# A change to a kernel

A Trainium2 kernel in raw Bass. Each change is traced through the code before it is run; then its result is given, and at the end why.

## The inputs

From the reference program:

~~~python
D_MODEL = 1024
BATCH = 1
SEQ = 256
DEPTH = 2
D_MIX = D_MODEL
HEAD_DIM = 64
N_Q_HEADS = 8
N_KV_HEADS = 2
GQA_GROUP = N_Q_HEADS // N_KV_HEADS
D_ATTN = N_Q_HEADS * HEAD_DIM
D_KV = N_KV_HEADS * HEAD_DIM
WINDOW = 128
ATT_BLOCK = 128
N_BUCKETS = 32
MAX_DISTANCE = 128
D_CONV = D_MIX // 4
CONV_WIDTH = 3
D_SGU = D_MIX // 4
SGU_GROUPS = 4
SGU_GROUP_DIM = D_SGU // SGU_GROUPS
SGU_CHUNK = 128
IN_SPLITS = (D_ATTN, D_KV, D_KV, D_CONV, D_CONV, D_CONV, D_SGU, D_SGU)
D_IN = D_ATTN + 2 * D_KV + 3 * D_CONV + 2 * D_SGU
PEER_HEADS = 8
PEER_TOPK = 16
N_KEYS = 128
N_EXPERTS = N_KEYS * N_KEYS
PEER_QDIM = 256
PEER_HALF = PEER_QDIM // 2
PEER_TOKEN_BLOCK = 128
EPS = 1e-6
NEG_INF = -1e30
CHUNK = 64
N_MIXERS = 2
N_GLA_LAYERS = (DEPTH + 1) // 2
N_LRU_LAYERS = DEPTH // 2
GLA_HEADS = 4
GLA_DK = D_MODEL // 2 // GLA_HEADS
GLA_DV = D_MODEL // GLA_HEADS
GLA_QK = GLA_HEADS * GLA_DK
GLA_VD = GLA_HEADS * GLA_DV
GLA_GATE_RANK = 16
GLA_GATE_TAU = 16.0
LRU_WIDTH = D_MODEL
def setup_inputs(seed=0):
    out = dict(first_inputs(seed))
    for name, value in second_inputs(seed + 1).items():
        if name != "x":
            out[name + "_2"] = value
    return out
def setup_inputs(seed=0):
    import zlib
    import numpy as np
    out = dict(_drawn_inputs(seed))
    spreads = {}
    factors = {'norm2_g': 3.172,
     'q_norm_g': 4.447,
     'k_norm_g': 3.824,
     'attn_sink': 12.035,
     'sgu_b': 13.806,
     'lru_b_r_2': 30.224,
     'lru_b_i_2': 8.0,
     'gla_b_gate_2': 3.655,
     'gla_norm_g_2': 3.745}
    for name, (base, spread) in spreads.items():
        noise = np.random.default_rng([zlib.crc32(name.encode()), seed]).standard_normal(out[name].shape)
        drawn = base * np.exp(spread * noise) if base else spread * noise
        out[name] = __import__('jax').numpy.asarray(drawn.astype(out[name].dtype))
    for name, factor in factors.items():
        out[name] = (out[name] * factor).astype(out[name].dtype)
    return out
~~~

## The kernel

This version passes the check below. Parts that the changes do not touch are left out, as marked.

~~~python
from contextlib import ExitStack
import numpy as np
import concourse.bass as bass
from concourse import mybir
P = 128
D = 1024
KT = D // P
T = 256
TB = T // P
DEPTH = 2
LAYERS = 2 * DEPTH
EPS = 1e-6
# ... lines 13 to 21 left out
BUCKETS, MAX_DIST = 32, 128
PH, TOPK, NKEYS = 8, 16, 128
EXPERTS, FE = 16, 512
GH, GDK, GDV, CHUNK, GRANK = 4, 128, 256, 64, 16
CONV2 = 4
SLOT = 16 * P
# ... lines 28 to 33 left out
ADA_SLOTS = ADA_PARTS * KT
EXP_SLOTS = 6
CAP = 64
LANE = 32
OVER = 12
PAIRS = EXPERTS // 2
TILES = PAIRS + OVER * LANE // P
PLACES = TILES * P
OWN = EXPERTS * EXP_SLOTS
EXTRA = OVER * EXP_SLOTS
LOADS = OWN + EXTRA
NS = 14
# ... lines 46 to 48 left out
SIDE = (2, 3, 4, 5)
BATCHES = (TILES + 1) // 2
def _tile_plan():
    n = 0
    at = [{} for _ in range(TILES)]
# ... lines 54 to 58 left out
    batch.append(take(4))
    at[0]["back"], = take(1)
    for p in range(TILES):
        (at[p]["gate"],), (at[p]["up"],), (at[p]["turn"],) = take(1), take(1), take(1)
        if p % 2 and p + 1 < TILES:
            batch.append(take(4))
        if p + 1 < TILES:
            at[p + 1]["back"], = take(1)
# ... lines 67 to 132 left out
def sums_before(l):
    return sum(len(added(n)) for n in range(l))
# ... lines 135 to 148 left out
COLS = {}
# ... lines 150 to 163 left out
ROOM = 24576
# ... lines 165 to 168 left out
SLOT_AT = tuple(("wide", 2048 * i) for i in range(7)) + tuple(("arena", 2048 * i) for i in (4, 5, 6, 0, 1, 2, 3))
ROWS = (TOP, TOP, TOP + 4096, TOP + 6144)
L1 = dict(bias=0, sgw=2048, qk=2560, v=3840, suv=4096, cb=5120, cc=5632, z=6144, yc=6660, kT=7172,
          vn=7428, lg=12288, pp=14336, pT=16384, qT=19456, ya=20480, ys=21504, sq2=22016, sq3=22528,
          rc=23552, tmp=23808)
FIRST_CONST = 2560
GLA_CONST = 512 + 256 + 512 + 128
# ... lines 176 to 185 stand in the diff
    return dict(gate=u + q["gate"], up=u + q["up"], turn=u + q["turn"], back=u + q["back"],
                down=tuple(u + d for d in q["down"]))
def batch_units(l, q):
    return tuple(UNIT_OF["tiles", l] + i for i in BATCH_AT[q])
def batch_tiles(q):
    return min(2 * q, TILES - 2)
def tile_loads(p):
    if p < PAIRS:
        return [(2 * EXP_SLOTS * p + 2 * s, 2 * EXP_SLOTS * p + 2 * s + 1) for s in range(EXP_SLOTS)]
    return [tuple(OWN + 4 * EXP_SLOTS * (p - PAIRS) + 4 * s + j for j in range(4)) for s in range(EXP_SLOTS)]
def x_count(i):
    return sum(4 if n % 2 else 6 if n <= 2 * DEPTH else 8 for n in range(1, i + 1))
def pair_count(i, s):
# ... lines 199 to 210 stand in the diff
            return ctx.enter_context(nc.sbuf_tensor(name, shape, dt))
        def sem(name):
            return ctx.enter_context(nc.semaphore(name))
        ring = sb("ring", [P, RING, SLOT])
        wide = sb("wide", [P, WIDE])
        keys_sb = sb("keys_sb", [P, 2 * PH, P])
        xT = sb("xT", [P, KT, T])
        with ExitStack() as brief:
            arena = brief.enter_context(nc.sbuf_tensor("arena", [P, ROOM], F32))
# ... lines 220 to 228 left out
        count = sb("count", [P, OVER * LANE])
        before = sb("before", [P, P])
        zeros = sb("zeros", [P, 512], BF16)
        extra_of = sb("extra_of", [P, 2 * OVER], U32)
# ... lines 233 to 256 left out
        acc = [accs[:, 512 * i:512 * (i + 1)] for i in range(4)]
        slot_landed = [sem(f"slot_landed{i}") for i in range(RING)]
        slot_read = [sem(f"slot_read{i}") for i in range(RING)]
        first_landed = [sem(f"first_landed{i}") for i in range(ADA_FIRST)]
        ada_landed = [sem(f"ada_landed{i}") for i in range(ADA_RING)]
# ... lines 262 to 268 stand in the diff
        tok_hi_ready, tok_lo_ready, o_hi_ready, ident_ready = (
            sem("tok_hi_ready"), sem("tok_lo_ready"), sem("o_hi_ready"), sem("ident_ready"))
        unit_full = [sem(f"unit_full{i}") for i in range(BANKS)]
        unit_taken = [sem(f"unit_taken{i}") for i in range(BANKS)]
        dve_step, act_step, pool_step = sem("dve_step"), sem("act_step"), sem("pool_step")
# ... lines 274 to 286 left out
        m_ready = sem("m_ready")
# ... lines 288 to 300 left out
        def room(at, *shape):
            n = int(np.prod(shape))
            v = arena[:, at:at + n]
            if len(shape) == 2:
                v = v.rearrange("p (a b) -> p a b", b=shape[1])
            elif len(shape) == 3:
                v = v.rearrange("p (a b c) -> p a b c", b=shape[1], c=shape[2])
            return v
        def exact(at, *shape):
            n = int(np.prod(shape))
            v = arena_r[:, at:at + n]
            return v.rearrange("p (a b) -> p a b", b=shape[1]) if len(shape) == 2 else v
        def spread(a, axis, shape):
            return a.unsqueeze(axis).broadcast_to(shape)
# ... lines 315 to 323 left out
        class Steps:
# ... lines 325 to 329 left out
            def sync(self, back=0):
                self.eng.wait_ge(self.sem, self.base + (self.n - back))
# ... lines 332 to 347 left out
        def ada_piece(i):
            if i == ADA_FIRST - 1:
                return arena[:, ADA_EXTRA_AT:ADA_EXTRA_AT + SLOT]
            at = (i if i < ADA_FIRST else (i - ADA_FIRST) % ADA_RING) * SLOT
            return wide[:, at:at + SLOT]
        def ada_free(i):
            return ada_read[i if i < ADA_FIRST else (i - ADA_FIRST) % ADA_RING]
        ada_sums = wide[:, ADA_RING * SLOT:(ADA_RING + 1) * SLOT]
        def ada_bank(l, part):
            return acc[3 if l == 1 and part == 0 else part]
# ... lines 358 to 361 left out
            return 16 * (i // PICKS * len(range(at, PICKS, NS)) + i % PICKS // NS + 1)
        def side_slot(h):
            where, at = SLOT_AT[NS - len(SIDE) + SIDE.index(h)]
            return arena[:, at:at + SLOT]
        def row_slot(i):
# ... lines 367 to 376 stand in the diff
            sp.dma_start(cols[:, :], small).then_inc(cols_landed, 16)
            sp.dma_start(xT[:, :, :], x.rearrange("(k p) t -> p k t", p=P)).then_inc(x_landed, 16)
            for i in range(ADA_FIRST):
                sp.dma_start(ada_piece(i), ada[i]).then_inc(first_landed[i], 16)
            def load(n):
                if n >= RING:
                    sp.wait_ge(slot_read[n % RING], n // RING)
                sp.dma_start(ring[:, n % RING, :], w[n]).then_inc(slot_landed[n % RING], 16)
            def extra_loads(l):
                sp.wait_ge(table_ready, l - DEPTH + 1)
                for p in range(PAIRS, TILES):
                    lanes = []
                    for j in range(4):
                        b = 4 * (p - PAIRS) + j
                        lanes.append((sp.value_load(extra_of[0:1, b:b + 1], min_val=0, max_val=EXPERTS - 1),
# ... lines 392 to 400 stand in the diff
                for n in range(done, end):
                    at = n - SLOT_OF["out", l] - RING
                    if l < DEPTH and 0 <= at < 2:
                        sp.wait_ge(m_ready, l + 1)
                        for i in range(2 * at, 2 * at + 2):
                            sp.dma_start(side_slot(SIDE[i]), side[l, i]).then_inc(side_landed[i], 16)
# ... lines 407 to 413 left out
            for s in range(4):
                sp.wait_ge(h_ready, 2 * LAYERS * KT + 2 * s + 2)
                sp.dma_start(out.rearrange("(k p) t -> p k t", p=P)[:, 2 * s:2 * s + 2, :],
                             hT[:, 2 * s:2 * s + 2, :]).then_inc(stored, 16)
            sp.wait_ge(stored, 16 * 4)
        @block.gpsimd
        def _(pool):
# ... lines 421 to 425 left out
                    pool.dma_start(ada_piece(i), ada[i]).then_inc(
                        ada_landed[(i - ADA_FIRST) % ADA_RING], 16)
            def expert_loads(l):
                for i in range(after_of(l) - ADA_RING, after_of(l)):
# ... lines 430 to 436 stand in the diff
                            b, c = divmod(n, 2)
                            u = UNIT_OF["tokens", l] + n
                            pool.wait_ge(tok_hi_ready, 2 * TB * (l - DEPTH) + n + 1)
                            wait_taken(pool, u)
                            cut = slice(c * 512, (c + 1) * 512)
# ... lines 442 to 449 stand in the diff
                    pool.dma_start(exp_slot(l, i), experts[l - DEPTH, 2 * p + half, s]).then_inc(exp_landed[at], 16)
            def gathers(l):
                for n in range(HB):
                    pool.wait_ge(idx_ready, HB * l + n + 1)
                    for k in range(TOPK):
# ... lines 455 to 460 left out
                        pool.indirect_dma_start(row_slot(i), None, rows[l], bass.IndirectOffsetOnAxis(
# ... lines 462 to 465 left out
            steps(g.iota(count[:, :], pattern=[[1, OVER * LANE]], base=1, channel_multiplier=0,
# ... lines 467 to 501 left out
            pool.dma_start(arena[:, 0:FIRST_CONST], first_const[0]).then_inc(const_landed, 16)
# ... lines 503 to 505 left out
            pool.dma_start(keys_sb[:, :, :], keys[0]).then_inc(keys_landed, 16)
            for l in range(LAYERS):
                if l:
                    pool.wait_ge(x_ready, x_count(2 * l))
                if 0 < l < DEPTH:
                    pool.dma_start(arena[:, 0:FIRST_CONST], first_const[l]).then_inc(const_landed, 16)
                    pool.dma_start(keys_sb[:, :, :], keys[l]).then_inc(keys_landed, 16)
                elif l == DEPTH:
                    pool.dma_start(arena[:, 0:GLA_CONST], gla_const).then_inc(const_landed, 16)
# ... lines 515 to 525 left out
        def _(pe):
# ... lines 527 to 530 left out
            def slot_mms(n, mms, ends=(), after=True, fresh=()):
                wait_slot(pe, n)
                ends = dict(ends)
                for i, (o, a, b, start, stop) in enumerate(mms):
# ... lines 535 to 573 left out
            def transposes(u, srcs):
                open_bank(u)
                for i, a in enumerate(srcs):
# ... lines 577 to 588 left out
            def ada_slots(n):
# ... lines 590 to 592 left out
                for i in todo:
                    l, part, k = i // ADA_SLOTS, i % ADA_SLOTS // KT, i % KT
# ... lines 595 to 599 left out
                    for g in range(4):
                        ins = mm(ada_bank(l, part)[32 * g:32 * g + 32, :],
                                 cact[:, l // DEPTH, k:k + 1].broadcast_to([P, 32]),
# ... lines 603 to 605 left out
            def sum_added(l, j):
                which, part = added(l)[j]
                pe.wait_ge(ada_added, KT * (sums_before(l) + j + 1))
                for g in range(4):
                    ins = mm(ada_bank(which, part)[32 * g:32 * g + 32, :], one[:, 0:1].broadcast_to([P, 32]),
# ... lines 611 to 613 left out
            def mod_cols(u, at, which):
                l, part = which[-1]
                pe.wait_ge(ada_row, ADA_PARTS * l + part + 1)
                open_bank(u)
                for i in range(len(which)):
                    for c in range(4):
                        row = arena[:, at + i * 512 + c * P:at + i * 512 + (c + 1) * P]
# ... lines 621 to 623 left out
            def out_proj(l):
                pe.wait_ge(m_ready, l + 1)
# ... lines 626 to 629 left out
            def first_mixer(l):
# ... lines 631 to 652 left out
                for b in range(TB):
# ... lines 654 to 656 left out
                    for c in range(HEADS // per):
                        open_bank(u)
                        for h in range(per):
                            j, i = divmod(c * per + h, 4)
# ... lines 661 to 724 left out
            def scores_of(l, h, blocks=range(TB)):
# ... lines 726 to 728 left out
                for i, b in enumerate(blocks):
                    for j in range(2):
                        ins = mm(bank(u)[:, i * T + j * P:i * T + (j + 1) * P],
                                 queries[:, h % 4, j * T + b * P:j * T + (b + 1) * P], keys_sb[:, 2 * h + j, :],
# ... lines 733 to 736 left out
            def weigh(l, n, g):
# ... lines 738 to 741 left out
                for k in range(first, first + size):
                    i = TOPK * n + k
                    last = n % PH == PH - 1 and k == TOPK - 1
                    for half in range(2):
                        ins = mm(o[:, half * 512:(half + 1) * 512], diag[:, i % (2 * GROUP), :],
                                 row_slot(PICKS * l + i)[:, D + half * 512:D + (half + 1) * 512],
                                 start=n % PH + k == 0, stop=last)
                        if last and half == 0:
# ... lines 750 to 789 left out
            def gla(l):
# ... lines 791 to 800 left out
                alr = arena[0:GRANK, L2["alr"]:L2["alr"] + T]
                u = UNIT_OF["z", l]
                for b in range(TB):
                    open_bank(u + b)
                    mm(bank(u + b)[:, :], alr[:, b * P:(b + 1) * P],
                       arena[0:GRANK, L2["wgu"]:L2["wgu"] + 512], start=True, stop=True).then_inc(
# ... lines 807 to 885 left out
            def moe(l):
                u = UNIT_OF["router", l]
                at, _ = COLS["rw"]
# ... lines 889 to 903 left out
                open_bank(u)
                for first, (o, b) in (((before, 0), (0, 0)), ((ones, 0), (16, 0)), ((before, 1), (16, 1)),
                                      ((ones, 0), (32, 0)), ((ones, 1), (32, 1))):
                    a, half = first
# ... lines 908 to 915 stand in the diff
                h = arena[:, MOE["act"]:MOE["act"] + 512]
                os = exact(MOE["o_hi"], D), exact(MOE["o_lo"], D)
                def place(q):
                    at = batch_tiles(q) * P
                    for c, u in enumerate(batch_units(l, q)):
                        open_bank(u)
                        for j in range(2):
                            k = 2 * c + j
                            for b in range(TB):
                                for part, tok in enumerate(toks):
                                    ins = mm(bank(u)[:, j * T:(j + 1) * T], tok[:, b, k * P:(k + 1) * P],
                                             to[:, b, at:at + 2 * P], start=b + part == 0, stop=b + part == TB)
                        ins.then_inc(unit_full[u % BANKS], 1)
                def turn_back(p):
                    u = tile_units(l, p)["back"]
                    open_bank(u)
                    for b in range(TB):
                        mm(bank(u)[:, b * P:(b + 1) * P], to[:, b, p * P:(p + 1) * P], ident_r[:, :],
                           start=True, stop=True)
                    for b in range(TB):
                        ins = mm(bank(u)[:, T:T + 1], back[:, b, p * P:(p + 1) * P], one[:, :],
                                 start=b == 0, stop=b == TB - 1)
# ... lines 938 to 945 stand in the diff
                        ins.then_inc(exp_read[exp_at(l, held.pop())], 1)
                def lanes_mm(o, act, loads, c, start, stop, last):
                    n = P // len(loads)
                    for j, i in enumerate(loads):
                        ins = mm(o[j * n:(j + 1) * n, :], act[:, j * n:(j + 1) * n],
                                 exp_slot(l, i)[:, c * 512:(c + 1) * 512], start=start, stop=stop,
                                 skip_group_check=True)
                        if c == j == 0:
                            release(ins)
                        if last and j < len(loads) - 1:
                            ins.then_inc(exp_read[exp_at(l, i)], 1)
                    if last and not stop:
                        ins.then_inc(exp_read[exp_at(l, loads[-1])], 1)
                    elif last:
# ... lines 960 to 966 stand in the diff
                    for name, first in (("gate", 0), ("up", 2)):
                        u = q[name]
                        open_bank(u)
                        for s in range(2):
                            wait_loads(loads[first + s])
                            for k in range(4):
                                ins = lanes_mm(bank(u), hs[:, 4 * s + k, half:half + P], loads[first + s], k, s + k == 0,
# ... lines 974 to 980 stand in the diff
                        wait_loads(loads[4 + c])
                        for k in range(4):
                            ins = lanes_mm(bank(u), aT[:, k, :], loads[4 + c], k, k == 0, k == 3, k == 3)
                        ins.then_inc(unit_full[u % BANKS], 1)
                def add(p):
                    q = tile_units(l, p)
                    bT = exact(MOE["bT"] + p % 2 * T, T)
                    for u in (q["back"], *q["down"]):
                        wait_taken(pe, u)
                    for d in range(KT):
                        for part, o in enumerate(os):
                            ins = mm(acc[d // 2][:, (d % 2) * T:(d % 2 + 1) * T], o[:, d * P:(d + 1) * P], bT,
                                     start=False, stop=p == TILES - 1 and part == 1, skip_group_check=True)
                            if d + part == 0:
                                release(ins)
# ... lines 996 to 1004 stand in the diff
                    mm(acc[b][:, :], zeros[:, 0:P], zeros[:, :], start=True, stop=False, skip_group_check=True)
                for p in range(TILES):
                    q = tile_units(l, p)
                    hidden(p)
                    if p:
# ... lines 1010 to 1016 stand in the diff
                    if p + 1 < TILES:
                        turn_back(p + 1)
                    down(p)
                add(TILES - 1)
# ... lines 1021 to 1034 left out
        def _(act):
# ... lines 1036 to 1064 left out
            def take_rows(at, which):
                for i, (l, part) in enumerate(which):
                    owner = [n for n in range(LAYERS) if (l, part) in added(n)]
                    if owner:
                        act.wait_ge(ada_summed, sums_before(owner[0]) + added(owner[0]).index((l, part)) + 1)
                    else:
                        last = ADA_SLOTS * l + KT * (part + 1) - 1
                        act.wait_ge(ada_free(last), 1 if last < ADA_FIRST else ada_uses(last))
                    af(arena[:, at + i * 512:at + (i + 1) * 512], ada_bank(l, part)[:, :],
                       ACT.Copy).then_inc(ada_row, 1)
            def first_mixer(l):
# ... lines 1076 to 1088 left out
                for i, name in enumerate(("cb", "cc")):
# ... lines 1090 to 1196 left out
            def gla(l):
# ... lines 1198 to 1203 left out
                take(u, arena[0:GRANK, L2["alr"]:L2["alr"] + T], bank(u)[0:GRANK, 0:T])
# ... lines 1205 to 1260 left out
            def moe(l):
# ... lines 1262 to 1264 left out
                tok_hi, hs, aT = exact(MOE["tok_hi"], TB, D), room(MOE["hs"], KT, 2 * P), room(MOE["aT"], 4, P)
                si = arena[:, MOE["si"]:MOE["si"] + 512]
                o_hi = exact(MOE["o_hi"], D)
                for b in range(TB):
                    for c in range(2):
                        u = UNIT_OF["tokens", l] + 2 * b + c
                        wait_full(act, u)
                        af(tok_hi[:, b, c * 512:(c + 1) * 512], bank(u)[:, :], ACT.Copy).then_inc(tok_hi_ready, 1)
                        take(u, room(MOE["hs"], TB, D)[:, b, c * 512:(c + 1) * 512], bank(u)[:, :])
                def take_places(q):
                    for c, u in enumerate(batch_units(l, q)):
                        o, i = hs[:, 2 * c:2 * c + 2, :], bank(u)[:, :].rearrange("p (a b) -> p a b", b=T)
# ... lines 1277 to 1279 left out
                def take_back(p):
                    u = tile_units(l, p)["back"]
# ... lines 1282 to 1284 left out
                    take(u, exact(MOE["bT"] + p % 2 * T, T), bank(u)[:, 0:T])
                take_places(0)
                take_back(0)
                for p in range(TILES):
                    q = tile_units(l, p)
# ... lines 1290 to 1295 left out
                    for c, u in enumerate(q["down"]):
                        wait_full(act, u)
                        af(o_hi[:, c * 512:(c + 1) * 512], bank(u)[:, :], ACT.Copy).then_inc(o_hi_ready, 1)
# ... lines 1299 to 1313 left out
        def _(dve):
            v = nc.vector
            steps = Steps(dve, dve_step)
            ts, tt, stt = v.tensor_scalar, v.tensor_tensor, v.scalar_tensor_tensor
            def took(ins, u):
                ins.then_inc(unit_taken[u % BANKS], 1)
            def gain_of(i, l, g):
                mod = mods_of[:, l % 2, :]
                steps(stt(gains_of[:, l % 2, i, :], mod[:, 8 + 24 * i:16 + 24 * i], 1.0, col((g, l)),
                          ALU.add, ALU.mult))
                steps.sync()
            def take_mods(u, which):
                wait_full(dve, u)
                for i, (l, part) in enumerate(which):
                    at = COLS["b_ada", l][0] + 16 * part
# ... lines 1329 to 1335 left out
            def add_piece(l, j, k):
                which, part = added(l)[j]
# ... lines 1338 to 1343 left out
                if k == 0:
                    dve.wait_ge(c_ready, 1)
                    ts(ada_sums, ada_piece(i), w, None, ALU.mult).then_inc(ada_added, 1)
                else:
                    dve.wait_ge(ada_added, KT * (sums_before(l) + j) + k)
                    stt(ada_sums, ada_piece(i), w, ada_sums, ALU.mult, ALU.add).then_inc(ada_added, 1)
# ... lines 1350 to 1359 left out
            def norm(i):
# ... lines 1361 to 1367 left out
                for k in range(KT):
                    g = gain[:, k:k + 1] if i < 2 * LAYERS else col("final_g", k)
                    stt(hT[:, k, :], xT[:, k, :], g, rstd[:, :], ALU.mult, ALU.mult).then_inc(
# ... lines 1371 to 1389 left out
            def first_mixer(l):
# ... lines 1391 to 1426 left out
                tt(q3, q3, spread(rs, 2, [P, 20, HD]), ALU.mult).then_inc(qk_ready, 1)
# ... lines 1428 to 1430 left out
                tt(vn3, vn3, spread(st[:, 2, 0:8], 2, [P, 8, 64]), ALU.mult).then_inc(vn_ready, 1)
# ... lines 1432 to 1462 left out
                for b in range(TB):
# ... lines 1464 to 1480 left out
                    ts(st[:, 3, 8 * b:8 * b + 8], top, -1.0, None, ALU.mult).then_inc(lg_ready, 1)
# ... lines 1482 to 1529 left out
                tt(ys, ys, spread(st[:, 1, 20:22], 2, [P, TB, 256]), ALU.mult).then_inc(ys_ready, 1)
# ... lines 1531 to 1533 left out
                tt(ya, ya, spread(st[:, 1, 24:26], 2, [P, TB, 512]), ALU.mult).then_inc(ya_ready, 1)
# ... lines 1535 to 1549 left out
                v.memset(psr[:, 14:15], 0.0).then_inc(m_ready, 1)
            def best(l, n):
# ... lines 1552 to 1571 left out
                steps(tt(c3, top[0].unsqueeze(2).broadcast_to([P, TOPK, TOPK]),
                         top[1].unsqueeze(1).broadcast_to([P, TOPK, TOPK]), ALU.add))
# ... lines 1574 to 1585 left out
                ts(gate[:, n, :], bv[:, :], bv[:, 0:1], None, ALU.subtract).then_inc(best_ready, 1)
                steps.sync()
                steps(ts(bp[:, 1, :], bp[:, 0, :], 4, None, ALU.logical_shift_right))
                steps(ts(bp[:, 2, :], bp[:, 0, :], TOPK - 1, None, ALU.bitwise_and))
# ... lines 1590 to 1592 left out
                eq = arena[:, EQ:EQ + 512].rearrange("p (s k a) -> p s k a", s=2, k=TOPK)
                steps(tt(eq, iota[:, :].unsqueeze(1).broadcast_to([P, 2 * TOPK, TOPK]).rearrange(
                    "p (s k) a -> p s k a", s=2), bf[:, :, :].unsqueeze(3).broadcast_to([P, 2, TOPK, TOPK]),
                    ALU.is_equal))
                steps.sync()
                steps(tt(eq, eq, tf[:, 0:2, :].unsqueeze(2).broadcast_to([P, 2, TOPK, TOPK]), ALU.mult))
# ... lines 1599 to 1602 left out
                stt(idx[:, n, :], pick[:, 0, :], float(NKEYS), pick[:, 1, :], ALU.mult, ALU.add).then_inc(
                    idx_ready, 1)
            def gate_of(l, n):
# ... lines 1606 to 1608 left out
                ts(gate[:, n, :], gate[:, n, :], gate_sum[:, n:n + 1], None, ALU.mult).then_inc(gate_ready, 1)
# ... lines 1610 to 1627 left out
            def take_picked(l, b):
                for c in range(2):
                    u = UNIT_OF["picked", l] + 2 * b + c
                    wait_full(dve, u)
                    for j in range(4):
                        d = 4 * c + j
                        o = xT[:, d, b * P:(b + 1) * P]
                        ins = stt(o, bank(u)[:, j * P:(j + 1) * P], mods_of[:, l % 2, 40 + d:41 + d], o,
# ... lines 1636 to 1663 left out
            def gla(l):
# ... lines 1665 to 1674 left out
                stt(e, zz, -1.0, zz, ALU.mult, ALU.max).then_inc(z_ready, 1)
                steps(ts(zz, zz, 0.0, None, ALU.min))
# ... lines 1677 to 1685 left out
                steps(tt(gs, gs, spread(room(L2["ng"], GDV), 1, [P, TB * GH, GDV]), ALU.mult))
# ... lines 1687 to 1695 left out
                for c in range(T // CHUNK):
                    if c >= 2:
                        dve.wait_ge(o_full, c - 1)
                    for a in range(2):
# ... lines 1700 to 1704 left out
                        else:
                            for h in range(2 * a, 2 * a + 2):
                                ins = stt(S[:, c % 2, h, :], S[:, (c - 1) % 2, h, :],
# ... lines 1708 to 1731 left out
                tt(o3, o3, spread(rs, 2, [P, 8, GDV]), ALU.mult).then_inc(o_ready, 1)
# ... lines 1733 to 1739 left out
                v.memset(psr[:, 14:15], 0.0).then_inc(m_ready, 1)
            def lru(l):
                lam, s, s2, p = col("lam"), st[:, 2, 0:8], st[:, 2, 8:16], st[:, 2, 16:24]
                stt(st[:, 0, 8:16], lam, -1.0, lam, ALU.mult, ALU.max).then_inc(lam_abs, 1)
# ... lines 1744 to 1746 left out
                steps(ts(s, st[:, 0, 0:8], 2.0, None, ALU.add))
# ... lines 1748 to 1754 left out
                steps(ts(p, s2, 1.0 / 15, 1.0 / 13, ALU.mult, ALU.add))
                for n in (11, 9, 7, 5, 3, 1):
# ... lines 1757 to 1759 left out
                    steps(ts(p, p, 1.0 / n, None, ALU.add))
                steps.sync()
                steps(tt(p, p, s, ALU.mult))
                steps(ts(s2, lam, -1.0, 0.0, ALU.mult, ALU.max))
                steps.sync()
                steps(stt(p, p, 2.0, s2, ALU.mult, ALU.add))
                steps.sync()
                ts(st[:, 1, 0:8], p, -8.0, None, ALU.mult).then_inc(lam_ready, 1)
                xc = room(L3["xc"], KT, T)
                for i in range(4):
                    wait_taken(dve, UNIT_OF["lru_x", l] + i)
                    for j in range(CONV2):
                        for k in range(2 * i, 2 * i + 2):
                            w_j = col("lcw", 8 * j + k)
                            if j == 0:
                                steps(ts(xc[:, k, :], xp[:, k, 0:T], w_j, col("lcb", k), ALU.mult, ALU.add))
                                continue
                            steps.sync(1)
                            ins = stt(xc[:, k, :], xp[:, k, j:j + T], w_j, xc[:, k, :], ALU.mult, ALU.add)
# ... lines 1779 to 1783 left out
                b_, hs = room(L3["b"], KT, T), room(L3["hs"], KT, T)
# ... lines 1785 to 1791 left out
                steps(stt(m, m, 1.0, t, ALU.add, ALU.mult))
                steps.sync()
                ts(m, m, -1.0, 1e-34, ALU.mult, ALU.max).then_inc(m_sq, 1)
# ... lines 1795 to 1798 left out
                for k in range(KT):
                    steps(v.tensor_tensor_scan(hs[:, k, :], a3[:, k, :], b_[:, k, :], 0.0, ALU.mult, ALU.add))
# ... lines 1801 to 1803 left out
                tt(mT, hs, room(L3["gate"], KT, T), ALU.mult).then_inc(m_ready, 1)
            def route(l):
# ... lines 1806 to 1808 left out
                steps(tt(biased.rearrange("p (b e) -> p b e", b=TB), scores.rearrange("p (b e) -> p b e", b=TB),
                         spread(col("rb"), 1, [P, TB, EXPERTS]), ALU.add))
# ... lines 1811 to 1813 left out
                for i, (e, op) in enumerate(((0, ALU.max), (0, ALU.min), (2, ALU.max), (2, ALU.min))):
# ... lines 1815 to 1837 left out
                for b in range(TB):
                    steps(ts(pickg[:, 4 * b:4 * b + 4], iota[:, 0:4], top[:, 16 + b:17 + b], None, ALU.is_equal))
                steps.sync()
                steps(ts(pickg[:, 8:16], pickg[:, 0:8], 1.0, -NEG, ALU.subtract, ALU.mult))
                steps(tt(r2.rearrange("p (g e) -> p g e", e=4), x4, spread(pickg[:, 0:8], 2, [P, 8, 4]), ALU.mult))
                steps.sync()
                steps(tt(r2.rearrange("p (g e) -> p g e", e=4), r2.rearrange("p (g e) -> p g e", e=4),
                         spread(pickg[:, 8:16], 2, [P, 8, 4]), ALU.add))
# ... lines 1846 to 1854 left out
                for b in range(TB):
                    steps(ts(r3[:, 16 * b:16 * b + 16], iota[:, 0:16], top[:, 16 + 2 * b:17 + 2 * b], None,
                             ALU.is_equal))
                steps.sync()
                for b in range(TB):
                    steps(stt(r3[:, 16 * b:16 * b + 16], iota[:, 0:16], top[:, 17 + 2 * b:18 + 2 * b],
                              r3[:, 16 * b:16 * b + 16], ALU.is_equal, ALU.add))
# ... lines 1862 to 1870 left out
                comb = sel[:, 7, :]
                steps(tt(comb.rearrange("p (b e) -> p b e", b=TB), r2b,
                         spread(top[:, 20:22], 2, [P, TB, EXPERTS]), ALU.mult))
                return r3, comb
            def places_of(l, mask, comb):
                row = tv[:, :, :].rearrange("p (r a) k -> p r (a k)", a=2)
                flat = tv[:, :, :].rearrange("p r k -> p (r k)")
                free = gate[:, :, :].rearrange("p n k -> p (n k)")
                u = UNIT_OF["rank", l]
                wait_full(dve, u)
                took(ts(flat[:, 32:80], bank(u)[:, 0:48], float(D), None, ALU.mult), u)
                wait_taken(dve, u)
# ... lines 1883 to 1902 stand in the diff
                more = free[:, 0:96].rearrange("p (e j) -> p e j", j=6)
                steps(tt(more, spread(n, 2, [P, EXPERTS, 6]), spread(row[:, 7, 0:6], 1, [P, EXPERTS, 6]), ALU.is_gt))
                steps.sync()
                steps(v.tensor_reduce(blocks, more, AX, ALU.add))
                steps(v.memset(row[:, 7, 16:32], 1.0))
# ... lines 1908 to 1911 left out
                table = free[:, 0:192].rearrange("p (b e) -> p b e", e=EXPERTS)
                steps(tt(table, spread(ends, 1, [P, OVER, EXPERTS]), spread(iota[:, 0:OVER], 2, [P, OVER, EXPERTS]),
# ... lines 1914 to 1918 left out
                steps(ts(extra_of[:, 0:OVER], owner, float(EXPERTS - 1), None, ALU.min))
                ts(extra_of[:, OVER:2 * OVER], owner, float(EXPERTS), None, ALU.is_lt).then_inc(table_ready, 1)
                over, at = row[:, 4, :], row[:, 5, :]
                both = [P, TB, EXPERTS]
                def two(a):
                    return a.rearrange("p (b e) -> p b e", b=TB)
                steps(stt(over, row[:, 1, :], float(CAP), mask, ALU.is_ge, ALU.mult))
                steps(ts(base, base, float(LANE), float(1 - CAP), ALU.mult, ALU.add))
                steps.sync()
                steps(tt(two(at), two(row[:, 1, :]), spread(base, 1, both), ALU.add))
# ... lines 1929 to 1931 left out
                a1, a2, w1, w2 = (row[:, 6, 2 * i:2 * i + 2] for i in range(4))
                steps(v.tensor_reduce(a1, two(at), AX, ALU.max))
                steps(v.tensor_reduce(a2, two(at), AX, ALU.add))
                steps.sync()
                steps(tt(a2, a2, a1, ALU.subtract))
                steps.sync()
                for a, w_ in ((a1, w1), (a2, w2)):
                    hit = free[:, 0:32]
                    steps(tt(two(hit), two(at), spread(a, 2, both), ALU.is_equal))
                    steps.sync()
                    steps(tt(hit, hit, comb, ALU.mult))
                    steps.sync()
# ... lines 1944 to 1960 stand in the diff
                        steps(ins)
            def moe(l):
                mask, comb = route(l)
                places_of(l, mask, comb)
                si = arena[:, MOE["si"]:MOE["si"] + 512]
                h = arena[:, MOE["act"]:MOE["act"] + 512]
                o_hi, o_lo = exact(MOE["o_hi"], D), exact(MOE["o_lo"], D)
                for p in range(TILES):
                    q = tile_units(l, p)
                    wait_taken(dve, q["back"])
                    wait_taken(dve, q["gate"])
                    wait_full(dve, q["up"])
                    took(stt(h, si, wgt[:, p % 2, 0:1], bank(q["up"])[:, :], ALU.mult, ALU.mult), q["up"])
                    for c, u in enumerate(q["down"]):
# ... lines 1975 to 1977 left out
                        took(tt(o_lo[:, cut], bank(u)[:, :], o_hi[:, cut].bitcast(F32), ALU.subtract), u)
# ... lines 1979 to 1991 left out
def _t5_buckets():
    d = np.arange(P)
    exact = BUCKETS // 2
    ratio = np.log(np.maximum(d, 1).astype(np.float32) / np.float32(exact)) / np.float32(
        np.log(MAX_DIST / exact))
    large = np.minimum(exact + (ratio * np.float32(BUCKETS - exact)).astype(np.int32), BUCKETS - 1)
    return np.where(d < exact, d, large)
def _tiles(a):
    n = a.shape[1] // 256
    return a.reshape(KT, P, n, 2, P).transpose(2, 1, 3, 0, 4).reshape(n, P, SLOT)
def _rows(a):
    m = a.shape[1] // 512
    return a.reshape(2, 4, P, m, 512).transpose(3, 0, 2, 1, 4).reshape(2 * m, P, SLOT)
def _stream(i):
    w = np.empty((SLOT_OF["end"], P, SLOT), np.float32)
# ... lines 2007 to 2009 left out
    for l in range(DEPTH):
        a = i["w_in"][l]
        put(("q", l), _rows(a[:, q_order]))
        put(("kv", l), a[:, 512:768].reshape(KT, P, 256).transpose(1, 0, 2).reshape(1, P, SLOT))
# ... lines 2014 to 2028 left out
    for name, key in (("lru_r", "lru_w_r_2"), ("lru_i", "lru_w_i_2")):
        put((name, l), i[key][0].reshape(4, 2, P, 2, P).transpose(2, 0, 3, 1, 4).reshape(1, P, SLOT))
    put(("out", l), _tiles(i["lru_w_out_2"][0]))
    return w
def _experts(i):
    e = np.empty((LAYERS - DEPTH, EXPERTS, EXP_SLOTS, P, SLOT), np.float32)
    for l in range(LAYERS - DEPTH):
        for s, name in ((0, "moe_w_gate_2"), (2, "moe_w_up_2")):
            a = i[name][l].reshape(EXPERTS, 2, 4, P, FE).transpose(0, 1, 3, 2, 4)
            e[l, :, s:s + 2] = a.reshape(EXPERTS, 2, P, SLOT)
        a = i["moe_w_down_2"][l].reshape(EXPERTS, 4, P, 2, 512).transpose(0, 3, 2, 1, 4)
        e[l, :, 4:6] = a.reshape(EXPERTS, 2, P, SLOT)
    return e
def _ada(i):
    a = np.stack([i["w_ada"][0], i["w_ada"][1], *i["ada_w_2"]])
    return np.ascontiguousarray(a.reshape(LAYERS, KT, P, ADA_PARTS, 4, 4, P).transpose(0, 3, 1, 2, 5, 4, 6).reshape(
        LAYERS * ADA_SLOTS, P, SLOT))
def _keys(i):
    return np.ascontiguousarray(i["peer_sub_keys"].transpose(0, 4, 1, 2, 3).reshape(DEPTH, P, 2 * PH, P))
def _small(i):
    t = np.zeros((P, NCOLS), np.float32)
    def put(name, a):
        at, n = COLS[name]
# ... lines 2052 to 2074 left out
    put("rw", i["router_w_2"].reshape(KT, P, EXPERTS).transpose(1, 0, 2).reshape(P, -1))
# ... lines 2076 to 2092 left out
def kernel(**inputs):
# ... lines 2094 to 2096 left out
    arrays = {
# ... lines 2098 to 2105 left out
        "keys": _keys(i),
# ... lines 2107 to 2110 left out
    args = [nc.dram_tensor(k, a.shape, F32, kind="ExternalInput").ap() for k, a in arrays.items()]
    args[-DEPTH:] = [args[-DEPTH:]]
    args.append(nc.dram_tensor("out_t", (D, T), F32, kind="ExternalOutput").ap())
# ... lines 2114 to 2116 left out
~~~

## The check

Each version is built for the chip and then run in the instruction-level simulator with its race detector on. The run must end, and the outputs must be finite and agree with the reference within bounds. A version can fail by a data race, a semaphore race, a deadlock, NaN or inf, wrong values, a read of memory that it has not written, or a refusal by the build. The simulator fills memory that was never written with NaN and refuses most reads of bytes that still belong to an earlier tile. The race detector takes semaphore waits and drains, with what follows from them, as order. Queue order serves between TensorE's matmuls and transposes, except in the row-tile case below; on another engine it does not order a compute instruction's write after an earlier compute instruction's read, whatever the distance. It also counts as data races, when nothing orders them, two engines on one PSUM bank and 32-partition quadrant, reads included; two matmuls from different row tiles of one tiling mode into one bank and quadrant; and two Pool instructions in which different Q7 cores both read or both write the same 16 partitions, the cores being counted from each operand's start partition. A wait on an engine's compute instruction covers its earlier compute instructions. Most reads of SBUF or PSUM bytes last written under another tensor's name are refused, padding included.

## Change 1, to the kernel above

~~~diff
--- before.py
+++ after.py
@@ -176,10 +176,15 @@
 L2 = dict(bg=0, ng=512, wgu=768, wa=1280, qT=1408, k=2432, v=3456, gs=5504, alr=7552,
           lg=12288, e=13312, kd=14336, S=16384, o=18432, osq=20480, gam=22528, zz=22560)
 L3 = dict(gate=0, xp=2048, xc=4120, r=18432, i=12288, a=14336, t=16384, m=18432, b=12288, hs=20480)
-MOE = dict(to=8192, back=11008, tmp=13824, o_hi=14336, o_lo=15360, tok_hi=16384, tok_lo=18432, hs=20480,
+MOE = dict(to=8192, back=11264, tmp=15360, o_hi=14336, o_lo=15360, tok_hi=16384, tok_lo=18432, hs=20480,
            si=22528, act=23040, aT=23552, bT=24064)
-EXP_AT = SLOT_AT[0:7] + SLOT_AT[10:14]
+OWN_RING, LANE_RING = 7, 2
+EXP_AT = SLOT_AT[0:OWN_RING] + (("keys", 0),) + SLOT_AT[10:14]
 NE = len(EXP_AT)
+ORDER = (0, 1, 8, 2, 3, 4, 9, 5, 6, 7, 10)
+RUNS = ((0, 4, 0), (4, 6, 3 * P), (10, 6, 7 * P))
+EXTRA_COL, STRIDE = 2 * P, 4 * P
+ROW = 3 * STRIDE
 def tile_units(l, p):
     u = UNIT_OF["tiles", l]
     q = TILE_AT[p]
@@ -199,12 +204,16 @@
     if i % 2:
         return x_count(i - 1) + s + 1
     return x_count(i - 1) + (2 * s + 2 if i > 2 * DEPTH else (2, 3, 5, 6)[s])
+def place_of(l, i):
+    if i < OWN:
+        n = (l - DEPTH) * OWN + i
+        return n % OWN_RING, n // OWN_RING
+    n, lane = divmod((l - DEPTH) * EXTRA + i - OWN, 4)
+    if lane == 0:
+        return OWN_RING + n % LANE_RING, n // LANE_RING
+    return OWN_RING + LANE_RING + lane - 1, n
 def uses_before(l, i):
-    m = (l - DEPTH) * LOADS + i
-    return m // NE
-def landings_to(l, i, extra):
-    at = ((l - DEPTH) * LOADS + i) % NE
-    return sum(1 for n in range((l - DEPTH) * LOADS + i + 1) if n % NE == at and (n % LOADS >= OWN) == extra)
+    return place_of(l, i)[1]
 def program(nc, x, w, side, experts, ada, small, first_const, gla_const, keys, rows, out):
     with ExitStack() as ctx:
         def sb(name, shape, dt=F32):
@@ -262,7 +271,6 @@
         ada_read = [sem(f"ada_read{i}") for i in range(ADA_FIRST)]
         ada_row, ada_added, ada_summed = sem("ada_row"), sem("ada_added"), sem("ada_summed")
         exp_landed = [sem(f"exp_landed{i}") for i in range(NE)]
-        extra_landed = [sem(f"extra_landed{i}") for i in range(NE)]
         exp_read = [sem(f"exp_read{i}") for i in range(NE)]
         mask_ready, spread_ready, back_ready, extra_ready, table_ready = (
             sem("mask_ready"), sem("spread_ready"), sem("back_ready"), sem("extra_ready"), sem("table_ready"))
@@ -367,10 +375,12 @@
             where, at = SLOT_AT[i % PICKS % NS]
             return (wide if where == "wide" else arena)[:, at:at + 2 * D]
         def exp_slot(l, i):
-            where, at = EXP_AT[((l - DEPTH) * LOADS + i) % NE]
+            where, at = EXP_AT[exp_at(l, i)]
+            if where == "keys":
+                return keys_sb[:, :, :].rearrange("p a b -> p (a b)")[:, at:at + SLOT]
             return (wide if where == "wide" else arena)[:, at:at + SLOT]
         def exp_at(l, i):
-            return ((l - DEPTH) * LOADS + i) % NE
+            return place_of(l, i)[0]
         block = ctx.enter_context(nc.Block())
         @block.sync
         def _(sp):
@@ -392,9 +402,10 @@
                                       sp.value_load(extra_of[0:1, OVER + b:OVER + b + 1], min_val=0, max_val=1)))
                     for s, loads in enumerate(tile_loads(p)):
                         for i, (e, used) in zip(loads, lanes):
-                            sp.wait_ge(exp_read[exp_at(l, i)], uses_before(l, i))
+                            if uses_before(l, i):
+                                sp.wait_ge(exp_read[exp_at(l, i)], uses_before(l, i))
                             sp.dma_start(exp_slot(l, i), experts[l - DEPTH].rearrange("e s p f -> p e s f")[
-                                :, bass.ds(e, 1), s, :], cond=used).then_inc(extra_landed[exp_at(l, i)], 16)
+                                :, bass.ds(e, 1), s, :], cond=used).then_inc(exp_landed[exp_at(l, i)], 16)
             done = 0
             for l in range(LAYERS):
                 end = SLOT_OF["out", l] + 4 if l >= DEPTH else SLOT_OF["pq", l] + PH - len(SIDE)
@@ -430,7 +441,7 @@
                     pool.wait_ge(ada_free(i), ada_uses(i))
                 pool.wait_ge(ada_summed, sums_before(l + 1))
                 for i in range(OWN):
-                    if i == NE:
+                    if i == OWN_RING:
                         tok = room(MOE["hs"], TB, D)
                         tok_hi, tok_lo = exact(MOE["tok_hi"], TB, D), exact(MOE["tok_lo"], TB, D)
                         for n in range(2 * TB):
@@ -442,8 +453,6 @@
                             g.tensor_tensor(tok_lo[:, b, cut], tok[:, b, cut], tok_hi[:, b, cut].bitcast(F32),
                                             ALU.subtract).then_inc(tok_lo_ready, 1)
                     at = exp_at(l, i)
-                    if EXP_AT[at][0] == "arena" and i < NE:
-                        pool.wait_ge(m_ready, l + 1)
                     if uses_before(l, i):
                         pool.wait_ge(exp_read[at], uses_before(l, i))
                     p, (s, half) = i // (2 * EXP_SLOTS), divmod(i % (2 * EXP_SLOTS), 2)
@@ -908,8 +917,8 @@
                     ins = mm(bank(u)[:, o:o + 16], a[:, :], mask[:, half, :], start=half == 0, stop=half == 1 or o == 0,
                              skip_group_check=True)
                 ins.then_inc(unit_full[u % BANKS], 1)
-                to = exact(MOE["to"], TB, PLACES)
-                back = room(MOE["back"], TB, PLACES)
+                to = exact(MOE["to"], TB, ROW)
+                back = room(MOE["back"], TB, ROW)
                 toks = exact(MOE["tok_hi"], TB, D), exact(MOE["tok_lo"], TB, D)
                 hs = room(MOE["hs"], KT, 2 * P)
                 aT = room(MOE["aT"], 4, P)
@@ -938,8 +947,7 @@
                     ins.then_inc(unit_full[u % BANKS], 1)
                 def wait_loads(loads):
                     for i in loads:
-                        sems = exp_landed if i < OWN else extra_landed
-                        pe.wait_ge(sems[exp_at(l, i)], 16 * landings_to(l, i, i >= OWN))
+                        pe.wait_ge(exp_landed[exp_at(l, i)], 16 * (uses_before(l, i) + 1))
                 held = []
                 def release(ins):
                     if held:
@@ -960,7 +968,7 @@
                         held.append(loads[-1])
                     return ins
                 def hidden(p):
-                    q, loads = tile_units(l, p), tile_loads(p)
+                    q, loads = tile_units(l, p), tile_loads(ORDER[p])
                     half = p % 2 * P
                     for u in batch_units(l, p // 2):
                         wait_taken(pe, u)
@@ -974,7 +982,7 @@
                                                s == 1 and k == 3, k == 3)
                         ins.then_inc(unit_full[u % BANKS], 1)
                 def down(p):
-                    q, loads = tile_units(l, p), tile_loads(p)
+                    q, loads = tile_units(l, p), tile_loads(ORDER[p])
                     wait_taken(pe, q["turn"])
                     for c, u in enumerate(q["down"]):
                         open_bank(u)
@@ -996,9 +1004,9 @@
                     if p == TILES - 1:
                         ins.then_inc(acc_full, 1)
                 pe.wait_ge(tok_lo_ready, 2 * TB * (l - DEPTH + 1))
-                pe.wait_ge(spread_ready, TB * (l - DEPTH + 1))
+                pe.wait_ge(spread_ready, TB * (len(RUNS) * (l - DEPTH) + 1))
                 place(0)
-                pe.wait_ge(back_ready, l - DEPTH + 1)
+                pe.wait_ge(back_ready, 2 * (l - DEPTH) + 1)
                 pe.wait_ge(ident_ready, 1)
                 turn_back(0)
                 for b in range(4):
@@ -1010,7 +1018,9 @@
                         add(p - 1)
                     wait_taken(pe, q["up"])
                     transposes(q["turn"], [h[:, i * P:(i + 1) * P] for i in range(4)])
-                    if p + 1 == PAIRS:
+                    if p == 1:
+                        pe.wait_ge(spread_ready, TB * len(RUNS) * (l - DEPTH + 1))
+                        pe.wait_ge(back_ready, 2 * (l - DEPTH + 1))
                         pe.wait_ge(extra_ready, l - DEPTH + 1)
                     if p % 2 and p + 1 < TILES:
                         place((p + 1) // 2)
@@ -1883,20 +1893,32 @@
                 place, n = row[:, 0, :], row[:, 2, 0:16]
                 steps(stt(place, row[:, 1, :], 1.0, mask, ALU.add, ALU.mult))
                 steps.sync()
-                to, back = exact(MOE["to"], TB, PLACES), room(MOE["back"], TB, PLACES)
-                own = [P, EXPERTS, CAP]
-                def by_expert(a, b):
-                    return a[:, b, 0:EXPERTS * CAP].rearrange("p (e r) -> p e r", r=CAP)
-                for b in range(TB):
-                    tt(by_expert(to, b), count[:, 0:CAP].unsqueeze(1).broadcast_to(own),
-                       spread(place[:, 16 * b:16 * b + 16], 2, own), ALU.is_equal).then_inc(spread_ready, 1)
-                dve.wait_ge(spread_ready, TB * (l - DEPTH + 1))
-                for b in range(TB):
-                    ins = tt(by_expert(back, b), by_expert(to, b).bitcast(F32), spread(comb[:, 16 * b:16 * b + 16], 2, own), ALU.mult)
-                    if b:
-                        ins.then_inc(back_ready, 1)
-                    else:
-                        steps(ins)
+                to, back = exact(MOE["to"], TB, ROW), room(MOE["back"], TB, ROW)
+                def by_expert(a, b, run):
+                    _, n, at = run
+                    return a[:, b, at:at + n * CAP].rearrange("p (e r) -> p e r", r=CAP)
+                def of_run(a, b, run):
+                    e, n, _ = run
+                    return spread(a[:, 16 * b + e:16 * b + e + n], 2, [P, n, CAP])
+                made = len(RUNS) * TB * (l - DEPTH)
+                for part in (RUNS[:1], RUNS[1:]):
+                    for run in part:
+                        for b in range(TB):
+                            tt(by_expert(to, b, run), count[:, 0:CAP].unsqueeze(1).broadcast_to([P, run[1], CAP]),
+                               of_run(place, b, run), ALU.is_equal).then_inc(spread_ready, 1)
+                    made += TB * len(part)
+                    dve.wait_ge(spread_ready, made)
+                    for run in part:
+                        for b in range(TB):
+                            last = run == part[-1] and b == TB - 1
+                            if last:
+                                steps.sync()
+                            ins = tt(by_expert(back, b, run), by_expert(to, b, run).bitcast(F32),
+                                     of_run(comb, b, run), ALU.mult)
+                            if last:
+                                ins.then_inc(back_ready, 1)
+                            else:
+                                steps(ins)
                 blocks, ends, base = row[:, 2, 16:32], row[:, 3, 0:16], row[:, 3, 16:32]
                 steps(ts(row[:, 7, 0:6], iota[:, 0:6], float(LANE), float(CAP), ALU.mult, ALU.add))
                 steps.sync()
@@ -1944,17 +1966,18 @@
                     steps(v.tensor_reduce(w_, two(hit), AX, ALU.add))
                     steps.sync()
                 for b in range(TB):
-                    t_, k_ = to[:, b, EXPERTS * CAP:PLACES], back[:, b, EXPERTS * CAP:PLACES]
-                    tmp = room(MOE["tmp"], OVER * LANE)
+                    t_, k_ = (a[:, b, :].rearrange("p (x s) -> p x s", s=STRIDE)[:, :, EXTRA_COL:EXTRA_COL + P]
+                              for a in (to, back))
+                    tmp, counts = room(MOE["tmp"], 3, P), count[:, :].rearrange("p (x s) -> p x s", s=P)
                     steps.sync()
-                    steps(ts(tmp, count[:, :], a1[:, b:b + 1], w1[:, b:b + 1], ALU.is_equal, ALU.mult))
-                    steps(ts(k_, count[:, :], a2[:, b:b + 1], w2[:, b:b + 1], ALU.is_equal, ALU.mult))
+                    steps(ts(tmp, counts, a1[:, b:b + 1], w1[:, b:b + 1], ALU.is_equal, ALU.mult))
+                    steps(ts(k_, counts, a2[:, b:b + 1], w2[:, b:b + 1], ALU.is_equal, ALU.mult))
                     steps.sync()
                     steps(tt(k_, k_, tmp, ALU.add))
                     steps.sync()
-                    steps(ts(tmp, count[:, :], a1[:, b:b + 1], None, ALU.is_equal))
+                    steps(ts(tmp, counts, a1[:, b:b + 1], None, ALU.is_equal))
                     steps.sync()
-                    ins = stt(t_, count[:, :], a2[:, b:b + 1], tmp, ALU.is_equal, ALU.add)
+                    ins = stt(t_, counts, a2[:, b:b + 1], tmp, ALU.is_equal, ALU.add)
                     if b:
                         ins.then_inc(extra_ready, 1)
                     else:
~~~

### Trace

**Step 1. The hunks.**
- `MOE` and constants: `back` 11008→11264, `tmp` 13824→15360, a 12-entry `EXP_AT` with a `keys_sb` slot, and new `ORDER`, `RUNS`, `ROW`.
- `place_of`: slot and use number of each expert load; `uses_before` follows it and `landings_to` goes.
- `extra_landed` is removed; `exp_landed` has NE=12 semaphores.
- `exp_slot`, `exp_at`: may return `keys_sb` bytes.
- SP `extra_loads`: skips a wait for 0, increments `exp_landed`.
- Pool `expert_loads`: token split at i=7 instead of 11; `m_ready` wait removed.
- PE `moe`: `to`/`back` shaped [2, 1536], a new `wait_loads`, `ORDER[p]` loads, split `spread_ready`/`back_ready` counts, a wait at p=1.
- DVE `places_of`: writes in runs; extras through strided views with `tmp` [3,128].

**Step 2. Constants and columns.** TILES = 8 + 12·32/128 = 11, OWN = 96, EXTRA = 72, ROW = 1536. `to` covers 8192..11264, `back` 11264..14336, `o_hi` starts at 14336. Runs: experts 0-3 at columns 0..255 (positions 0,1); 4-9 at 384..767 (positions 3,4,5, tiles 2,3,4); 10-15 at 896..1279 (positions 7,8,9, tiles 5,6,7). Extras at 256, 768 and 1280 are positions 2, 6 and 10, where `ORDER` gives 8, 9, 10. The layout agrees. The last `place(5)` reads 1152..1407, so the unwritten columns 1408..1535 are not touched. `half` at p=10 is 0 while batch 5 starts at tile 9; that line is unchanged, and position 10 still holds lanes 8-11, so the change leaves this as it was.

**Step 3. Spread and back counts.** Per layer DVE gives 6 `spread_ready` and 2 `back_ready`. PE waits 2·(3·0+1)=2 and 1 before `place(0)` and `turn_back(0)`, which read columns 0..255 only; `turn_back(1)` at p=0 reads 128..255. At p=1 it waits 6, 2 and `extra_ready` 1, ahead of `place(1)` (256..511). At l=3 the first waits are 8 and 3. One engine supplies each count in order, and `steps.sync()` precedes the `back_ready` instruction. This holds.

**Step 4. Does `tmp` on top of `o_lo` race?** The last `stt(t_, ..., tmp, ...)` increments only `extra_ready`, and the p=0 `o_lo` write comes before PE's p=1 wait. However, `took(stt(h, ...), q["up"])` follows it on DVE; PE's `wait_taken(pe, q["up"])` covers DVE's earlier instructions, then the transposes, ACT's copy and `down(0)` follow, and DVE waits for `down` to be full before writing `o_lo`. Order exists through that chain.

**Step 5. Are the new views legal?** `a[:, b, :]` split by s=512 and cut at 256:384 is [P,3,128]; `counts` is 384 = 3·128; `tmp` is the same shape. Partitions stay on dim 0 and the rest are element steps, as the Trainium skill's SBUF page demands.

**Step 6. Who uses the lane slots before SP?** Slot 7 is `keys_sb`, last read by PE in layer 1; slots 8-11 are arena 0, 2048, 4096, 6144. SP waits `table_ready`, which DVE signals after the rank matmuls and thus after `m_ready`. Own loads now use `wide` only, so the removed `m_ready` wait has no arena load left to guard. Slots 0-6 are filled by Pool and 7-11 by SP, so no semaphore mixes two sources. Skipped conditional loads relied on a completed increment before this change too.

**Step 7. Own ring of 7.** Load 7 waits for `exp_read[0] >= 1`. The token split comes just before it, and PE needs `tok_lo_ready` before any tile, so the split does not sit behind the ring wait. Tile 0 uses loads 0..11 in pairs. After gate s=1 (loads 2,3) load 3 is held; up s=2 waits for loads 4,5, which sit in fresh slots 4,5 and need no release. Loads 6,7 need slots 6 and 0, and load 0 was released at gate s=0. Later, where the next load wait after a held load m is for own loads, it is for m+1 and m+2, both less than 7 away. The own ring moves.

**Step 8. Lane slots: can the held release be what the next load needs?** Tile 8, l=2: load i = 96+4s+j gives `divmod(4s+j, 4)` = (s, j). Lane 3 is slot 7+2+3-1 = 11, use number s. SP's wait is `exp_read[11] >= s`; PE's is `exp_landed[11] >= 16*(s+1)`. One slot serves lane 3.

PE at position 2 (`ORDER[2]` = 8), gate:
- s=0, k=3: `last` true, `stop` false. Lanes 0,1,2 increment, and `if last and not stop` increments `exp_read[11]` to 1.
- s=1, k=3: `stop` true. Lanes 0,1,2 increment by `if last and j < len(loads) - 1`; lane 3 goes to `held.append(loads[-1])` and does not increment. The returned instruction takes `unit_full`.

Then up: `open_bank(u)`, then `wait_loads(loads[2])`, and only afterwards the first `lanes_mm`, whose `if c == j == 0: release(ins)` would pop the held load.

`wait_loads(loads[2])` loops over all four lanes; for lane 3 it needs `exp_landed[11] >= 48`. SP must issue s=2, lane 3, and before it executes `sp.wait_ge(exp_read[exp_at(l, i)], 2)`, with `exp_read[11]` equal to 1.

**Step 9. Is there another way out?** `held` and `release` are local to `moe`; `release` is called only in `lanes_mm` and in `add`. Between gate and up in `hidden` neither is called: the printed lines go from `ins.then_inc(unit_full[u % BANKS], 1)` to the next name, `open_bank(u)`, `wait_loads`. `open_bank` is defined outside and cannot reach `held`. SP's wait does not depend on `used`; the condition applies to the DMA only, so unused lanes block as well. Before the change the slots cycled over 11, and a held load was never the one required by the loads immediately next, so the delayed release was harmless.

Each side waits for the other: PE for the third landing in slot 11, SP for the second read of slot 11, whose increment rides on a matmul behind PE's wait.

**Step 10. Anything sooner?** Positions 0 and 1 run on own loads and pass by step 7. At position 2 gate, s=0 needs loads with use 0, and s=1 needs lane 0 in slot 8 (use 0) and lanes 1-3 after one read, all of which increment at s=0. So the first stop is up, s=2, of position 2 in layer 2, on every schedule. No race on the printed lines precedes it.

**Step 11. Forecast.** The column layout, counts, overlays and own ring hold. The single slot for lane 3, combined with the increment deferred past the next `wait_loads`, closes a cycle between PE and SP that no data or timing avoids. The run is expected to stop there.

Verdict before the run: it deadlocks (chance of passing: 3 in 100).

### Result

The version deadlocked.

~~~text
DeadlockException: Deadlock detected!
simulate(): machine quiescent with 43 timeline(s) still parked — deadlock:
  core 0 I-14389: parked on SemWait { wait: SyncWait { sync_type: semaphore, id: 163, ant_name: Some("unit_full1"), wait_mode: sem_ge_imm, wait_value: Some(48), wait_reg: None }, receive_overhead_ns: 8 }
  core 0 I-18341: parked on SemWait { wait: SyncWait { sync_type: semaphore, id: 162, ant_name: Some("unit_full0"), wait_mode: sem_ge_imm, wait_value: Some(48), wait_reg: None }, receive_overhead_ns: 7 }
  core 0 I-18909: parked on SemWait { wait: SyncWait { sync_type: semaphore, id: 152, ant_name: Some("exp_read11"), wait_mode: sem_ge_imm, wait_value: Some(2), wait_reg: None }, receive_overhead_ns: 0 }
  core 0 I-4716: parked on SemWait { wait: SyncWait { sync_type: semaphore, id: 144, ant_name: Some("exp_read3"), wait_mode: sem_ge_imm, wait_value: Some(4), wait_reg: None }, receive_overhead_ns: 8 }
  core 0 I-8542: parked on SemWait { wait: SyncWait { sync_type: semaphore, id: 140, ant_name: Some("exp_landed11"), wait_mode: sem_ge_imm, wait_value: Some(48), wait_reg: None }, receive_overhead_ns: 29 }
[cut]
~~~

## Trying a fix

Step 8 found this fault: PE's parked `exp_landed11` wait for 48 and SP's parked `exp_read11` wait for 2 are its two sides. The two-slot ring went to lane 0, whereas `held` always keeps lane 3; lane 3 needs that ring.

~~~diff
--- before.py
+++ after.py
@@ -210,7 +210,7 @@
         return n % OWN_RING, n // OWN_RING
     n, lane = divmod((l - DEPTH) * EXTRA + i - OWN, 4)
-    if lane == 0:
+    if lane == 3:
         return OWN_RING + n % LANE_RING, n // LANE_RING
-    return OWN_RING + LANE_RING + lane - 1, n
+    return OWN_RING + LANE_RING + lane, n
 def uses_before(l, i):
     return place_of(l, i)[1]
~~~

Lane 3 alternates between slots 7 and 8, so load s=2 reuses the slot of s=0, released before s=1 is held; lanes 0, 1 and 2 take 9, 10 and 11 and release at once. With 18 uses per layer the parity carries over, and NE stays 12. The remaining risk is what the deadlock hid: stale bytes under skipped loads, the overlays, and the half chosen at position 10. Those look sound or unchanged, so a pass is likely. Chance of passing: 77 in 100.

The patched version passed the check.

The pass confirms that the cycle is gone and shows no other fault in the check; it was not run on a chip. The patch cures the fault and leaves the number of waits as it was: lane 3's second load loses its wait and lane 0's second load gains one. It gives up lane 0's second slot, so that lane's next load waits for its last read. "`held` always keeps lane 3" is too wide: `held` takes lane 3 only where a group of four lanes ends with `stop`, and own pairs hold their second load. Position 10's `half` is not proven.

## Why change 1 failed

The rule is in the code: two engines' semaphore waits must not each need an increment that stands behind the other wait. Before the change the slots cycled over 11, so the next four loads never needed the slot of a held one. With one slot for a lane, its increment has to come before the wait for its next load; with two it may come one load later. A chip would hang too (not run).

The trace in hindsight. Step 8 decided it, and the trace's steps 8 to 10 hold. Step 10's place is borne out as well: I-4716 (likely Pool) waits for `exp_read3` to reach 4, that is for own load 31, and loads 3, 10 and 17 were read while 24, of the next own tile, was not. Step 4's "DVE waits for `down` to be full" and step 6's link from `table_ready` back to `m_ready` rest partly on left-out lines. Step 2 left position 10's `half` open, since ACT's copy is partly left out. The failing run does not reach the later positions; the patched version's pass settles these doubts only for the check.

To carry over. When a change shortens a buffer ring or deals its slots out anew, check every read-release that is deferred to a later instruction: no wait in front of that instruction may need a load that itself waits for this release.
